# One decoder step: four gated FFNs, attention and retention mixers, adaptive normalisation

A Trainium2 kernel in raw Bass, and a series of changes to it. Each change is traced through the code, then its result is given.

The kernel runs six sublayers on one core: four gated FFNs, an attention and pooling mixer (`even_*`) and a retention mixer (`odd_*`), each between two `boundary` steps that normalise and, but for the last, modulate. Each float32 operand of `products` is split into a high and a low part (`WH`/`WL`, `HH`/`HL`, `GH`/`GL`), and `products` sums three matmul products per chunk into PSUM. Weights arrive as units in two alternating slots: a DMA fills `RAW`, ScalarE writes `WH`, VectorE writes `WL`, and `lo_done` and `unit_done` hand the slots back and forth. `PS[0]` and `PS[1]` hold unit results, `PS[2]` and `PS[3]` serve the sums of squares and the modulation blocks among other things. All engines run their own streams, and only counted semaphore waits order them; several tensors share bytes, such as `Y` with `HL` and `G32` with `SQ`.

## The inputs

The reference program's inputs, by name, type and shape:

~~~text
x_prompt: float32 [1, 512, 1024]
x_sample: float32 [8, 1, 1024]
c_prompt: float32 [1, 1024]
c_sample: float32 [8, 1024]
cache_k: float32 [1, 40, 128, 8, 64]
cache_v: float32 [1, 40, 128, 8, 64]
state_pool: float32 [1, 8, 15, 512]
state_ret: float32 [1, 8, 4, 256, 512]
page_table: int32 [8, 4]
w_ada: float32 [2, 1024, 9216]
b_ada: float32 [2, 9216]
norm_pre: float32 [2, 3, 1024]
norm_post: float32 [2, 3, 1024]
ffn_w_in: float32 [2, 2, 1024, 5632]
ffn_w_out: float32 [2, 2, 2816, 1024]
w_in_even: float32 [1, 1024, 2048]
sb_bias: float32 [1, 8]
pool_w: float32 [1, 4, 128, 128]
pool_scale: float32 [1, 512]
w_out_even: float32 [1, 1024, 1024]
w_in_odd: float32 [1, 1024, 6144]
w_out_odd: float32 [1, 2048, 1024]
~~~

## The kernel

This version passes the check below. Parts that the changes do not touch are left out, as marked.

~~~python
from contextlib import ExitStack
import concourse.bass as bass
from concourse import mybir
F32 = mybir.dt.float32
F32R = mybir.dt.float32r
I32 = mybir.dt.int32
ACT = mybir.ActivationFunctionType
ALU = mybir.AluOpType
AX = mybir.AxisListType
P = 128
DM = 1024
SEQ = 512
NS = 8
KC = DM // P
HP = SEQ // 2
HS = NS // 2
HT = HP + HS
FF = 2816
FC = FF // P
NB = 1 + NS
HEADS = 8
HD = 64
PAST = 512
PAGES = PAST // P
PHYS = 40
WINDOWS = (2, 4, 8, 16)
BUF = 15
RH = 4
RV = 512
VT = RV // P
EPS = 1e-6
W8 = 8 * P
W11 = 11 * P
PLAN = [("in0", 2 * FC, W8), ("out0", 16, W11), ("evin", 16, W8), ("evout", 8, W8),
        ("in1", 2 * FC, W8), ("out1", 16, W11), ("in2", 2 * FC, W8), ("out2", 16, W11),
        ("odin", 48, W8), ("odout", 16, W8), ("in3", 2 * FC, W8), ("out3", 16, W11)]
BASE, WIDTH = {}, []
# ... lines 38 to 40 left out
UNITS = len(WIDTH)
SUB = {"out0": 0, "evout": 1, "out1": 2, "out2": 3, "odout": 4, "out3": 5}
CHUNKS = 2 * 9 * KC
INPUTS = ["in0", "evin", "in1", "in2", "odin", "in3"]
CG = 32
GROUPS = CHUNKS // KC
# ... lines 47 to 57 left out
ADA = {n: ada_slots(b) for b, n in enumerate(INPUTS)}
def ada_at(name, i):
    return ADA[name][i] if i < len(ADA[name]) else []
def ada_loads(name, i):
    c0 = 24 * INPUTS.index(name) + 24
    end = c0 + 16 if name != "in3" else c0
    def reach(n):
        done = [c for step in ADA[name][:n] for what, c in step if what == "block"]
        return min(end, (done[-1] if done else c0 - 1) + 3)
    return range(reach(i - 1) if i else c0 + 1, reach(i))
def width(u):
    return WIDTH[u] if u < UNITS else 0
def decoder_step(nc, x_t, c_t, k_pages, v_pages, pool_past, ret_past, table, w_ada, b_ada, g_pre, g_post,
                 w_in, w_out, w_even, w_evout, w_odd, w_odout, bias_b, pool_w, pool_s, rope_c, rope_s, decay,
                 gammas, pool_r, y_t, k_t, v_t, pool_p, pool_n, ret_p, ret_n):
    with ExitStack() as ctx:
        def sem(name):
            return ctx.enter_context(nc.semaphore(name))
        top = [nc.sbuf_base + (-nc.sbuf_base) % 64]
        def at(name, shape, offset, dt=F32):
            return nc.alloc_sbuf_tensor_at(name, [P] + shape, dt, offset=offset)
        def size(shape):
            n = 4
            for d in shape:
                n *= d
            return n
        def sb(name, shape, dt=F32):
            t = at(name, shape, top[0], dt)
            top[0] += (size(shape) + 63) // 64 * 64
            return t
        X = sb("X", [KC, 2, HT])
        HH = sb("HH", [KC, 2, HT], F32R)
        low_at = top[0]
        HL = sb("HL", [KC, 2, HT], F32R)
        Y = at("Y", [KC, 2, HT], low_at)
        hi_at = low_at - size([KC, 2, HT])
        G_at = top[0]
        GH = sb("GH", [FC, 2, HT], F32R)
        GL = sb("GL", [FC, 2, HT], F32R)
        G_end = top[0]
        AFIRST = at("AFIRST", [16, W8], G_at)
        RAW = sb("RAW", [2, W11])
        WH = sb("WH", [2, W11], F32R)
        ads_at = top[0] + size([W8])
        WL = sb("WL", [2, W11], F32R)
        ADS = at("ADS", [2 * P], ads_at)
        AW = sb("AW", [2, W8])
        MOD = sb("MOD", [CHUNKS, NB])
        CS = at("CS", [KC, NB], G_at + size([16, W8]))
        CSP = sb("CSP", [KC, CG])
        SA1 = sb("SA1", [CHUNKS])
        SA2 = sb("SA2", [CHUNKS])
        ONES = sb("ONES", [P])
        ACC = sb("ACC", [2, HT])
        sq_at = top[0]
        SQ = sb("SQ", [2, 2, HT])
        sg_at = top[0]
        SG = sb("SG", [2, 2, HT])
        VAR = sb("VAR", [2, HT])
        RS = sb("RS", [2, HT])
        ns_at = top[0]
        NT = sb("NT", [2, HT])
        IDENT = sb("IDENT", [P])
        SR = sb("SR", [2, RV])
        assert top[0] <= nc.sbuf_usable_end, (top[0], nc.sbuf_usable_end)
        GAIN = at("GAIN", [96], ns_at)
        G32 = SQ
        g = G_at
        VF = at("VF", [4, SEQ], g)
        OH = at("OH", [KC, 2, HT], g, F32R)
        OL = at("OL", [KC, 2, HT], g + size([KC, 2, HT]), F32R)
        g += 2 * size([KC, 2, HT])
        QP = at("QP", [4, SEQ], g); g += size([4, SEQ])
        KP = at("KP", [4, SEQ], g); g += size([4, SEQ])
        VP = at("VP", [4, SEQ], g); g += size([4, SEQ])
        KV = at("KV", [2, PAGES, 4 * P], g); g += size([2, PAGES, 4 * P])
        QKVS = at("QKVS", [12, NS], g); g += size([12, NS])
        QB = at("QB", [4, NS, 2], g); g += size([4, NS, 2])
        BIAS = at("BIAS", [PAGES * NS * HEADS], g); g += size([256])
        TRI = at("TRI", [P], g); g += size([P])
        UP = at("UP", [4, 16 + SEQ], g); g += size([4, 16 + SEQ])
        US = at("US", [4, NS, 16], g); g += size([4, NS, 16])
        PWT = at("PWT", [4, P], g); g += size([4, P])
        RCP = at("RCP", [4, 16], g); g += size([4, 16])
        UD = at("UD", [4, NS], g); g += size([4, NS])
        OS = at("OS", [4, NS], g); g += size([4, NS])
        PSC = at("PSC", [4], g); g += 64
        PT = at("PT", [NS * PAGES], g, I32); g += size([32])
        assert g <= G_end, (g, G_end)
        LEN = [SEQ - P * j for j in range(4)]
        OFF = [sum(LEN[:j]) for j in range(4)]
        CAUSAL = sum(LEN)
        a = hi_at
        ZS = at("ZS", [2, CAUSAL], a); a += size([2, CAUSAL])
        SP = at("SP", [2, CAUSAL], a); a += size([2, CAUSAL])
        ZN = at("ZN", [3, 256], a); a += size([3, 256])
        OF = at("OF", [2, 2, HT], a); a += size([2, 2, HT])
        assert a <= G_at
        UA = at("UA", [4, 16 + SEQ], hi_at)
        UB = at("UB", [4, 16 + SEQ], hi_at + size([4, 16 + SEQ]))
        g = G_at
        O32 = at("O32", [16, 2, HT], g)
        OGL = at("OGL", [16, 2, HT], g, F32R)
        g += size([16, 2, HT])
        OGH = at("OGH", [16, 2, HT], g, F32R)
        QR = at("QR", [2, SEQ], g); g += size([2, SEQ])
        KR = at("KR", [2, SEQ], g); g += size([2, SEQ])
        QRS = at("QRS", [2, NS], g); g += size([2, NS])
        KRS = at("KRS", [2, NS], g); g += size([2, NS])
        PRD = at("PRD", [2, NS], g); g += size([2, NS])
        QKS = at("QKS", [3, NS], g); g += 128
        VSF = at("VSF", [4, NS], g); g += size([4, NS])
        VQ = at("VQ", [4, NS], g); g += size([4, NS])
        XS = at("XS", [2, 4, NS], g); g += size([2, 4, NS])
        KDEC = at("KDEC", [RH, 4], g); g += 64
        VR = at("VR", [4, RV], g); g += size([4, RV])
        KT = at("KT", [4, 2 * P], g); g += size([4, 2 * P])
        SGO = at("SGO", [4, 2, HT], g); g += size([4, 2, HT])
        OO = at("OO", [4, 2, HT], g)
        VFO = at("VFO", [4, 2, HT], g); g += size([4, 2, HT])
        SC = at("SC", [CAUSAL], g)
        RP = at("RP", [2, RV], g); g += size([CAUSAL])
        DEC = at("DEC", [SEQ], g); g += size([SEQ])
        COS = at("COS", [2, HT], g); g += size([2, HT])
        SIN = at("SIN", [2, HT], g); g += size([2, HT])
        TR = at("TR", [3, 2, HT], g); g += size([3, 2, HT])
        assert g <= G_end, (g, G_end)
        SEL = at("SEL", [NS, P], sq_at)
        VS = at("VS", [RV], ns_at)
        SR2 = at("SR2", [2, RV], sg_at)
        STATE = [SR[:, 0, :], SR[:, 1, :], SR2[:, 0, :], SR2[:, 1, :]]
        PS = [ctx.enter_context(nc.psum_tensor(f"PS{i}", [P, 2, 512], F32)) for i in range(4)]
        ST = PS[2]
        ADAP = PS[3]
# ... lines 192 to 197 left out
        sa_ok = sem("sa_ok")
        hi_done = sem("hi_done"); lo_done = sem("lo_done"); unit_done = sem("unit_done")
        ada_mm = sem("ada_mm"); ads_ready = sem("ads_ready"); ada_turned = sem("ada_turned")
        mod_part = sem("mod_part"); mod_ready = sem("mod_ready")
        gate_evac = sem("gate_evac"); up_evac = sem("up_evac"); gh_done = sem("gh_done"); gl_done = sem("gl_done")
        y_act = sem("y_act"); y_dve = sem("y_dve"); acc_step = sem("acc_step")
        sum_done = sem("sum_done"); var_ok = sem("var_ok"); ln_ok = sem("ln_ok"); exp_ok = sem("exp_ok")
        newton = sem("newton"); y_scaled = sem("y_scaled"); x_upd = sem("x_upd")
        sq_ready = sem("sq_ready"); sq_used = sem("sq_used")
        t_ready = sem("t_ready"); samp = sem("samp"); h32_ready = sem("h32_ready"); hh_ready = sem("hh_ready")
        h_ready = sem("h_ready")
        out_done = sem("out_done")
        y_out = sem("y_out")
# ... lines 211 to 221 left out
        oh_ready = sem("oh_ready"); ol_ready = sem("ol_ready")
        ident_ok = sem("ident_ok")
        EV = BASE["evin"]
        def even_sp(sp, load_unit, load_norm_chunks):
            load_unit("evin", 0, 0)
            load_unit("evin", 0, 1)
            load_norm_chunks(1)
            sp.wait_ge(h_ready, KC + 1)
            for dst, src in ((PWT[:], pool_w), (RCP[:], pool_r), (PSC[:], pool_s), (BIAS[:], bias_b),
                             (US[:, :, :, 0:BUF], pool_past), (PT[0:1, :], table)):
                sp.dma_start(dst, src).then_inc(ev_in, 16)
            for i in range(2, 16):
                load_unit("evin", i - i % 2, i % 2)
            for i in range(8):
                load_unit("evout", i - i % 2, i % 2)
        def even_pe(pe, products, ada_step):
            def scores_past(b):
                pe.wait_ge(qb_ready, 1)
                pe.wait_ge(kv_in[b % 2], 64 * (b // 2 + 1))
                for p in range(PAGES):
                    for t in range(4):
                        c = p * 64 + b * HEADS + 2 * t
                        last = nc.tensor.matmul(PS[2][:, 0, c:c + 2], KV[:, b % 2, p, t * P:(t + 1) * P],
                                                QB[:, t, b, :], start=True, stop=True)
                last.then_inc(kv_used, 1)
            def values_past(b):
                n = NS + b
                pe.wait_ge(kv_in[n % 2], 64 * (n // 2 + 1))
                for t in range(4):
                    for p in range(PAGES):
                        c = p * 64 + b * HEADS + 2 * t
                        last = nc.tensor.matmul(PS[3][:, 1, 64 + b * 8 + 2 * t:66 + b * 8 + 2 * t],
                                                KV[:, n % 2, p, t * P:(t + 1) * P], ZN[:, 2, c:c + 2],
                                                start=(p == 0), stop=(p == PAGES - 1))
                last.then_inc(kv_used, 1)
            for i in range(16):
                pe.wait_ge(lo_done, EV + i + 3)
                if i >= 2:
                    pe.wait_ge(ev_dve, i - 1)
                products(i % 2, i % 2, HH, HL, 0, KC, True, True, (h_ready, KC) if i == 0 else None)
                ada_step("evin", i)
                if 6 <= i < 14:
                    scores_past(i - 6)
            ada_step("evin", 16)
            pe.wait_ge(ident_ok, 3)
            pe.wait_ge(ev_act, 16)
            pe.wait_ge(ev_dve, 16)
            for i in range(4):
                for t in range(4):
                    last = nc.tensor.transpose(PS[i // 2][:, i % 2, t * P:(t + 1) * P],
                                               VF[:, t, i * P:(i + 1) * P], IDENT[:])
                last.then_inc(vt_done, 1)
            pe.wait_ge(zn_dve, 2)
            nc.tensor.matmul(PS[3][:, 0, 64:320], TRI[:], ZN[:, 1, :], start=True, stop=False)
            for p in range(1, PAGES):
                for q in range(p):
                    last = nc.tensor.matmul(PS[3][:, 0, 64 + 64 * q:128 + 64 * q], ONES[:],
                                            ZN[:, 1, 64 * p:64 * p + 64], start=False,
                                            stop=(p == PAGES - 1 and q == p - 1))
            last.then_inc(zn_sum, 1)
            pe.wait_ge(d_ready, 1)
            for g in range(4):
                nc.tensor.matmul(PS[2][:, 1, NS * g:NS * g + NS], PWT[:, g, :], UD[:, g, :],
                                 start=True, stop=True)
            for g in range(4):
                pe.wait_ge(vp_ready, g + 1)
                src = (UA, UB)[g % 2]
                nc.tensor.matmul(PS[g // 2][:, g % 2, 0:SEQ], PWT[:, g, :], src[:, g, 16:16 + SEQ],
                                 start=True, stop=True).then_inc(pool_mm, 1)
            def scores(h):
                t, r = h // 2, HD * (h % 2)
                for j in range(4):
                    n = 4 * h + j
                    if n >= 2:
                        pe.wait_ge(z_dve, n - 1)
                    nc.tensor.matmul(PS[0][:, j % 2, 0:LEN[j]], KP[r:r + HD, t, j * P:(j + 1) * P],
                                     QP[r:r + HD, t, j * P:SEQ], start=True, stop=True).then_inc(z_done, 1)
            pe.wait_ge(pool_evac, 4)
            scores(0)
# ... lines 301 to 329 left out
            for n in range(8):
                pe.wait_ge(lo_done, u0 + n + 3)
                pe.wait_ge(y_act, KC + n + 1)
                pe.wait_ge(y_dve, KC + n + 1)
                products(n % 2, n % 2, OH, OL, 0, KC, True, True)
        def halves(ap):
            return ap.rearrange("p (a b) -> p a b", a=2)
        def even_act(act, split_hi, evac_y, load_blocks):
            for i in range(16):
                u = EV + i + 2
                split_hi(u - u % 2, u % 2, width(u))
                act.wait_ge(unit_done, EV + i + 1)
                load_blocks("evin", i)
                dst = ((QP, KP, VF)[i // 4][:, i % 4, :] if i < 12 else UP[:, i % 4, 16:16 + SEQ])
# ... lines 344 to 350 left out
            def split_of(m, dst, cols):
                nc.scalar.activation(OH[:, dst, :, 0:cols], OF[:, m % 2, :, 0:cols], ACT.Copy).then_inc(oh_ready, 1)
# ... lines 353 to 454 left out
            def split_ol(m, seq, dst, cols):
                dve.wait_ge(oh_ready, seq + 1)
                nc.vector.tensor_tensor(OL[:, dst, :, 0:cols], OF[:, m % 2, :, 0:cols],
                                        OH[:, dst, :, 0:cols].bitcast(F32), ALU.subtract).then_inc(ol_ready, 1)
# ... lines 459 to 495 left out
        def even_pool(pool):
            def mask(h, ready, done):
                pool.wait_ge(ready, h + 1)
                for j in range(4):
                    m = SP[:, h % 2, OFF[j]:OFF[j] + P]
                    last = nc.gpsimd.affine_select(out=m, in_=m, pattern=[[1, P]], compare_op=ALU.is_gt, fill=0.0,
                                                   base=0, channel_multiplier=-1)
                last.then_inc(done, 1)
            page = {}
            def pages(n):
# ... lines 506 to 508 left out
                for p in range(PAGES):
                    at_ = n % NS * PAGES + p
                    row = pool.value_load(PT[0:1, at_:at_ + 1], min_val=0, max_val=PHYS - 1)
                    pool.dma_start(KV[:, n % 2, p, :], src[bass.ds(row, 1)].rearrange(
                        "o p n -> (o p) n")).then_inc(kv_in[n % 2], 16)
            pool.wait_ge(h_ready, KC + 1)
            nc.gpsimd.memset(TRI[:], 1.0).then_inc(ident_ok, 1)
            pool.wait_ge(ident_ok, 2)
# ... lines 517 to 548 left out
        OD = BASE["odin"]
        def head_unit(h, i):
            return OD + 12 * h + i
        def odd_sp(sp, load_unit, load_norm_chunks):
            for h in range(RH):
                for i in range(12):
                    load_unit("odin", 12 * h + i - i % 2, i % 2)
                    if i == 1 and h == 0:
                        load_norm_chunks(4)
                        sp.wait_ge(h_ready, 4 * KC + 1)
                        for dst, src in ((COS[:], rope_c), (SIN[:], rope_s), (KDEC[:], gammas)):
                            sp.dma_start(dst, src).then_inc(od_in, 16)
                    if i == 2:
                        if h:
                            sp.wait_ge(sc_ready, 4 * h)
                        sp.dma_start(DEC[:], decay[h]).then_inc(dec_in, 16)
            for i in range(16):
                load_unit("odout", i - i % 2, i % 2)
        def odd_pe(pe, products, ada_step):
            for h in range(RH):
                for i in range(12):
                    u = head_unit(h, i)
                    pe.wait_ge(lo_done, u + 3)
                    if i in (2, 4):
                        pe.wait_ge(turn_half, 2 * h + i // 2)
                    elif i in (3, 5):
                        pe.wait_ge(rot, 2 * h + i // 2)
                    elif i > 5:
                        pe.wait_ge(vg_evac, 8 * h + i - 5)
                    if h and i < 2:
                        pe.wait_ge(oo_act, 4 * h)
                    products(i % 2, i % 2, HH, HL, 0, KC, True, True, (h_ready, 4 * KC) if h + i == 0 else None)
                    if i % 2:
                        ada_step("odin", 6 * h + i // 2)
                    if 4 <= i < 8:
                        t = i - 4
                        pe.wait_ge(rot, 2 * h + 2)
                        if t:
                            pe.wait_ge(kt_evac, 4 * h + t)
                        for d in range(2):
                            last = nc.tensor.transpose(PS[2][:, 0, d * P:(d + 1) * P],
                                                       KR[:, d, t * P:(t + 1) * P], IDENT[:])
                        last.then_inc(kt_done, 1)
                    if i == 8:
                        pe.wait_ge(prd_ready, h + 1)
                        nc.tensor.matmul(PS[3][:, 1, 128:144], ONES[:], PRD[:].rearrange("p a b -> p (a b)"),
                                         start=True, stop=True)
                        pe.wait_ge(vsf_ready, h + 1)
                        pe.wait_ge(kt_evac, 4 * h + 4)
                        for t in range(4):
                            last = nc.tensor.transpose(PS[2][0:NS, 0, t * P:(t + 1) * P], VSF[:, t, :], IDENT[:])
                        last.then_inc(vs_done, 1)
                        pe.wait_ge(vs_ready, h + 1)
                    if i >= 8:
                        t = i - 8
                        pe.wait_ge(vr_evac, 4 * h + t) if 4 * h + t else None
                        for f in range(4):
                            last = nc.tensor.transpose(PS[2][:, 0, f * P:(f + 1) * P],
                                                       VFO[:, f, t // 2, (t % 2) * P:(t % 2 + 1) * P], IDENT[:])
                        last.then_inc(vr_done, 1)
                        for k in range(4):
                            n = 16 * h + 4 * t + k
                            b, d = n % 16 // 2, n % 2
                            if d == 0:
                                if n:
                                    pe.wait_ge(st_new, n)
                                nc.tensor.matmul(PS[2][:, 1, :], SEL[0:NS, b, :], VS[0:NS, :],
                                                 start=True, stop=True).then_inc(vb_done, 1)
                            pe.wait_ge(st_in[n % 4], 16 * (n // 4 + 1))
                            for e in range(4):
                                c = 64 + d * 32 + e * 8 + b
                                last = nc.tensor.matmul(PS[3][:, 1, c:c + 1], STATE[n % 4][:, e * P:(e + 1) * P],
                                                        QRS[:, d, b:b + 1], start=True, stop=True)
                            last.then_inc(cross_done, 1)
                pe.wait_ge(vg_evac, 8 * h + 8)
                for j in range(4):
                    for d in range(2):
                        last = nc.tensor.matmul(PS[j // 2][:, j % 2, 0:LEN[j]], KR[:, d, j * P:(j + 1) * P],
                                                QR[:, d, j * P:SEQ], start=(d == 0), stop=(d == 1))
                    last.then_inc(sc_done, 1)
# ... lines 629 to 657 left out
            for n in range(8):
                for half in range(2):
                    pe.wait_ge(lo_done, u0 + 2 * n + half + 3)
                    if half == 0:
                        pe.wait_ge(y_act, 4 * KC + n + 1)
# ... lines 663 to 665 left out
        def odd_act(act, split_hi, evac_y, rsqrt, counts, load_blocks):
            for h in range(RH):
                gamma = 1.0 - 2.0 ** (-5 - h)
                for i in range(12):
# ... lines 670 to 673 left out
                    if i >= 4:
                        act.wait_ge(unit_done, u - 1)
                        if i < 8:
                            nc.scalar.activation(VFO[:, i - 4], PS[i % 2][:, :, 0:HT], ACT.Copy).then_inc(vg_evac, 1)
# ... lines 678 to 707 left out
        def odd_dve(dve, split_lo, ada_evac, clear_acc, add_y, refine, counts):
# ... lines 709 to 734 left out
            for h in range(RH):
                gamma = 1.0 - 2.0 ** (-5 - h)
                for i in range(12):
                    u = head_unit(h, i) + 2
                    split_lo(u - u % 2, u % 2, width(u))
                    if i < 4:
                        if h + i == 0:
# ... lines 742 to 747 left out
                            last.then_inc(sel_ok, 1)
                        dve.wait_ge(unit_done, u - 1)
                        turn(i // 2, h, i)
                        if i == 3:
# ... lines 752 to 826 left out
        def odd_pool(pool):
            def state_in(n):
                pool.dma_start(STATE[n % 4], ret_past[n]).then_inc(st_in[n % 4], 16)
            pool.wait_ge(h_ready, 4 * KC + 1)
            for n in range(4):
                state_in(n)
# ... lines 833 to 852 left out
        def _(sp):
            def load_unit(name, i, s):
                src, first = unit_src[name]
                w = WIDTH[BASE[name]]
                row = src[first + i + s]
                u = BASE[name] + i
                sp.wait_ge(lo_done, u + s + 1)
                sp.dma_start(RAW[:, s, 0:w], row).then_inc(raw_in[s], 16)
            def load_norm_chunks(b):
                c0 = 16 + 24 * b
                for c in range(c0, c0 + KC + (b < 5)):
                    sp.wait_ge(ada_mm, c + 1)
                    sp.dma_start(AW[:, c % 2, :], w_ada[c]).then_inc(ada_in[c % 2], 16)
# ... lines 866 to 893 left out
            sp.wait_ge(y_out, 16 * KC)
        @block.tensor
        def _(pe):
            def ada_block(c, w):
                g, k = c // KC, c % KC
                if k == 0 and g:
                    pe.wait_ge(mod_ready, g)
                for j in range(4):
                    last = nc.tensor.matmul(ADAP[CG * j:CG * j + CG, 0, 0:2 * P], CSP[:, k, :],
                                            w[:, 2 * P * j:2 * P * j + 2 * P], start=(k == 0), stop=(k == KC - 1),
                                            tile_position=(0, CG * j))
                last.then_inc(ada_mm, 1)
            def ada_turn(g):
                pe.wait_ge(ident_ok, 1)
                pe.wait_ge(ads_ready, g + 1)
                for h in range(2):
                    last = nc.tensor.transpose(ADAP[:, 0, 2 * P + h * P:3 * P + h * P], ADS[:, h * P:h * P + P],
                                               IDENT[:])
                last.then_inc(ada_turned, 1)
            def chunk(c):
                pe.wait_ge(ada_in[c % 2], 16 * (c // 2 - 7))
                ada_block(c, AW[:, c % 2, :])
            def ada_step(name, i):
                for what, n in ada_at(name, i):
                    if what == "turn":
                        ada_turn(n)
                    else:
                        chunk(n)
            def products(s, pair, xh, xl, k0, n, first, last_k, per_chunk=None):
                for k in range(n):
                    if per_chunk is not None:
                        pe.wait_ge(per_chunk[0], per_chunk[1] + k + 1)
                    for t, (w, x) in enumerate(((WH, xh), (WH, xl), (WL, xh))):
                        for half in range(2):
                            last = nc.tensor.matmul(
                                PS[pair][:, half, 0:HT], w[:, s, k * P:(k + 1) * P], x[:, k0 + k, half, :],
                                start=(first and k == 0 and t == 0), stop=(last_k and k == n - 1 and t == 2))
                last.then_inc(unit_done, 1)
            def ffn(f):
                u0, o0 = BASE[f"in{f}"], BASE[f"out{f}"]
                sub = SUB[f"out{f}"]
                def body(i, first):
                    for s in range(2):
                        j = 2 * i + s
                        u = u0 + 2 * j
                        wait_h = (h_ready, KC * sub) if first and s == 0 else None
                        pe.wait_ge(lo_done, u + 3)
                        pe.wait_ge(gate_evac, FC * f + j + 1)
                        products(0, 0, HH, HL, 0, KC, True, True, wait_h)
                        pe.wait_ge(lo_done, u + 4)
                        pe.wait_ge(up_evac, FC * f + j + 2)
                        products(1, 1, HH, HL, 0, KC, True, True)
                        ada_step(f"in{f}", 2 * i + s)
                for i in range(11):
                    body(i, i == 0)
                pe.wait_ge(gl_done, FC * (f + 1))
                with pe.Fori(0, 4) as i:
                    for s in range(2):
                        n = 2 * i + s
                        pe.wait_ge(y_act, KC * sub + n + 1)
                        pe.wait_ge(y_dve, KC * sub + n + 1)
                        for half in range(2):
                            pe.wait_ge(lo_done, o0 + 4 * i + 2 * s + half + 3)
                            products(half, s, GH, GL, 11 * half, 11, half == 0, half == 1)
            def sum_squares(src, start, stop):
                for half in range(2):
                    last = nc.tensor.matmul(ST[:, half, 0:HT], ONES[:], src[:, half, :], start=start, stop=stop)
                return last
            def boundary(b):
                if b > 0:
                    pe.wait_ge(acc_step, 9 * b)
                    sum_squares(ACC[:], True, True).then_inc(sum_done, 1)
                if 0 < b < 6:
                    for c in range(KC // 2):
                        chunk(16 + 24 * b + c)
                if b < 6:
                    for c in range(KC):
                        pe.wait_ge(sq_ready, KC * b + c + 1)
                        last = sum_squares(SQ[:, c % 2], c == 0, c == KC - 1)
                        last.then_inc(sq_used, 1)
                if b == 0:
                    for c in range(16):
                        pe.wait_ge(first_in[c // 4], 16)
                        ada_block(c, AFIRST[:, c, :])
                        if c % KC == KC - 1:
                            ada_turn(c // KC)
                if b < 6:
                    for c in range(KC // 2 if b else 0, KC):
                        chunk(16 + 24 * b + c)
            pe.wait_ge(silu_c, 1)
            pe.wait_ge(const_ok, 1)
            boundary(0)
            ffn(0)
            boundary(1)
            even_pe(pe, products, ada_step)
            boundary(2)
            ffn(1)
            boundary(3)
            ffn(2)
            boundary(4)
            odd_pe(pe, products, ada_step)
            boundary(5)
            ffn(3)
            boundary(6)
        @block.scalar
        def _(act):
            def split_hi(i, s, w):
                if w:
                    act.wait_ge(unit_done, i + s - 1)
                    act.wait_ge(raw_in[s], 8 * i + 16)
                    nc.scalar.activation(WH[:, s, 0:w], RAW[:, s, 0:w], ACT.Copy).then_inc(hi_done, 1)
            def first_units():
                for s in range(2):
                    act.wait_ge(raw_in[s], 16)
                    nc.scalar.activation(WH[:, s, 0:W8], RAW[:, s, 0:W8], ACT.Copy).then_inc(hi_done, 1)
            def evac_y(n, pair, sub, u):
                act.wait_ge(acc_step, 9 * sub + n + 1)
                act.wait_ge(mod_ready, 3 * sub + 3)
                act.wait_ge(unit_done, u + 1)
                nc.scalar.activation(SQ[:, pair], PS[pair][:, :, 0:HT], ACT.Square)
                nc.scalar.activation(Y[:, n, :, 0:HP], PS[pair][:, :, 0:HP], ACT.Copy,
                                     scale=MOD[:, 24 * sub + 16 + n, 0:1]).then_inc(y_act, 1)
            def load_blocks(name, i):
                for c in ada_loads(name, i):
                    act.wait_ge(ada_mm, c + 1)
                    act.dma_start(AW[:, c % 2, :], w_ada[c]).then_inc(ada_in[c % 2], 16)
            def ffn(f):
                u0, o0 = BASE[f"in{f}"], BASE[f"out{f}"]
                sub = SUB[f"out{f}"]
                def body(i, widths):
                    for s in range(2):
                        j = 2 * i + s
                        u = u0 + 2 * j
                        split_hi(u + 2, 0, widths[2 * s])
                        act.wait_ge(up_evac, FC * f + j + 1)
                        act.wait_ge(unit_done, u + 1)
                        load_blocks(f"in{f}", 2 * i + s)
                        nc.scalar.activation(SG[:, s], PS[0][:, :, 0:HT], ACT.Silu).then_inc(gate_evac, 1)
                        split_hi(u + 2, 1, widths[2 * s + 1])
                        act.wait_ge(up_evac, FC * f + j + 3)
                        act.wait_ge(const_ok, 1)
                        nc.scalar.activation(GH[:, j], G32[:, s], ACT.Copy).then_inc(gh_done, 1)
                for i in range(10):
                    body(i, [W8] * 4)
                body(10, [W8, W8, W11, W11])
                def body_out(i, widths):
                    for s in range(2):
                        n = 2 * i + s
                        u = o0 + 2 * n
                        split_hi(u + 2, 0, widths[2 * s])
                        split_hi(u + 2, 1, widths[2 * s + 1])
                        evac_y(n, s, sub, u + 1)
                with act.Fori(0, 3) as i:
                    body_out(i, [W11] * 4)
                nxt = width(o0 + 16)
                body_out(3, [W11, W11, nxt, nxt])
            def rsqrt(r):
                act.wait_ge(var_ok, r + 1)
                nc.scalar.activation(RS[:], VAR[:], ACT.Ln).then_inc(ln_ok, 1)
                act.wait_ge(ln_ok, r + 1)
                nc.scalar.activation(RS[:], RS[:], ACT.Exp, scale=-0.5).then_inc(exp_ok, 1)
            def boundary(b, counts):
                if b > 0:
                    rsqrt(counts["r"]); counts["r"] += 1
                if b < 6:
                    for c in range(KC):
                        if b > 0:
                            act.wait_ge(x_upd, KC * (b - 1) + c + 1)
                        if KC * b + c >= 2:
                            act.wait_ge(sq_used, KC * b + c - 1)
                        if b == 0 and c == 0:
                            act.wait_ge(x_in, 16)
                        nc.scalar.activation(SQ[:, c % 2], X[:, c], ACT.Square).then_inc(sq_ready, 1)
                    rsqrt(counts["r"]); counts["r"] += 1
                    if b == 0:
                        first_units()
                    act.wait_ge(mod_ready, 3 * b + 2)
                    for c in range(KC):
                        act.wait_ge(t_ready, KC * b + c + 1)
                        nc.scalar.activation(Y[:, c, :, 0:HP], Y[:, c, :, 0:HP], ACT.Identity,
                                             bias=MOD[:, 24 * b + c, 0:1],
                                             scale=MOD[:, 24 * b + 8 + c, 0:1]).then_inc(h32_ready, 1)
                    for c in range(KC):
                        act.wait_ge(samp, 2 * b + 2)
                        act.wait_ge(h32_ready, KC * b + c + 1)
                        nc.scalar.activation(HH[:, c], Y[:, c], ACT.Copy).then_inc(hh_ready, 1)
            counts = {"r": 0}
            act.wait_ge(c_in, 16)
# ... lines 1082 to 1097 left out
        def _(dve):
            def split_lo(i, s, w):
                if w:
                    dve.wait_ge(hi_done, i + s + 1)
                    nc.vector.tensor_tensor(WL[:, s, 0:w], RAW[:, s, 0:w], WH[:, s, 0:w].bitcast(F32),
                                            ALU.subtract).then_inc(lo_done, 1)
            def fill_mod(g):
                dve.wait_ge(ada_turned, g + 1)
# ... lines 1106 to 1112 left out
            def evac_rows(g):
                dve.wait_ge(ada_mm, KC * g + KC + 2)
                nc.vector.tensor_copy(ADS[:], ADAP[:, 0, 0:2 * P]).then_inc(ads_ready, 1)
            def ada_evac(name, i):
                for what, n in ada_at(name, i):
                    if what == "turn":
                        fill_mod(n)
                    elif n % KC == KC - 1:
                        evac_rows(n // KC)
            def clear_acc(sub):
                if sub:
                    dve.wait_ge(sum_done, sub)
                nc.vector.memset(ACC[:], 0.0).then_inc(acc_step, 1)
            def add_y(n, pair, sub):
                dve.wait_ge(y_act, KC * sub + n + 3)
                dve.wait_ge(mod_ready, 3 * sub + 3)
                nc.vector.tensor_tensor(
                    Y[:, n, :, HP:HT], PS[pair][:, :, HP:HT],
                    MOD[:, 24 * sub + 16 + n, 1:NB].rearrange("p (a b) -> p a b", a=2),
                    ALU.mult).then_inc(y_dve, 1)
                dve.wait_ge(acc_step, 9 * sub + n + 1)
                nc.vector.tensor_tensor(ACC[:], ACC[:], SQ[:, pair], ALU.add).then_inc(acc_step, 1)
            def ffn(f):
                u0, o0 = BASE[f"in{f}"], BASE[f"out{f}"]
                sub = SUB[f"out{f}"]
                def body(i, widths):
                    for s in range(2):
                        j = 2 * i + s
                        u = u0 + 2 * j
                        split_lo(u + 2, 0, widths[2 * s])
                        split_lo(u + 2, 1, widths[2 * s + 1])
                        dve.wait_ge(gate_evac, FC * f + j + 2)
                        dve.wait_ge(unit_done, u + 2)
                        nc.vector.tensor_tensor(G32[:, s], SG[:, s], PS[1][:, :, 0:HT],
                                                ALU.mult).then_inc(up_evac, 1)
                        ada_evac(f"in{f}", 2 * i + s)
                        dve.wait_ge(gh_done, FC * f + j + 1)
                        nc.vector.tensor_tensor(GL[:, j], G32[:, s], GH[:, j].bitcast(F32),
                                                ALU.subtract).then_inc(gl_done, 1)
                for i in range(10):
                    body(i, [W8] * 4)
                body(10, [W8, W8, W11, W11])
                clear_acc(sub)
                def body_out(i, widths):
                    for s in range(2):
                        n = 2 * i + s
                        u = o0 + 2 * n
                        split_lo(u + 2, 0, widths[2 * s])
                        split_lo(u + 2, 1, widths[2 * s + 1])
                        add_y(n, s, sub)
                with dve.Fori(0, 3) as i:
                    body_out(i, [W11] * 4)
                nxt = width(o0 + 16)
                body_out(3, [W11, W11, nxt, nxt])
            def variance(r, src, scale, eps):
                nc.vector.tensor_scalar(VAR[:], src, scale, eps, ALU.mult, ALU.add).then_inc(var_ok, 1)
            def refine(r):
                dve.wait_ge(exp_ok, r + 1)
                nc.vector.scalar_tensor_tensor(NT[:], RS[:], -0.5, VAR[:], ALU.mult, ALU.mult).then_inc(newton, 1)
                dve.wait_ge(newton, 3 * r + 1)
                nc.vector.tensor_tensor(NT[:], NT[:], RS[:], ALU.mult).then_inc(newton, 1)
                dve.wait_ge(newton, 3 * r + 2)
                nc.vector.scalar_tensor_tensor(RS[:], NT[:], 1.5, RS[:], ALU.add, ALU.mult).then_inc(newton, 1)
                dve.wait_ge(newton, 3 * r + 3)
            def boundary(b, counts):
                if b > 0:
                    r = counts["r"]; counts["r"] += 1
                    dve.wait_ge(sum_done, b)
                    variance(r, ST[:, :, 0:HT], 1.0 / DM, EPS)
                    refine(r)
                    for c in range(KC + 1):
                        if c < KC:
                            nc.vector.tensor_tensor(Y[:, c], Y[:, c], RS[:], ALU.mult).then_inc(y_scaled, 1)
                        if c > 0:
                            dve.wait_ge(y_scaled, KC * (b - 1) + c)
                            nc.vector.tensor_tensor(X[:, c - 1], X[:, c - 1], Y[:, c - 1],
                                                    ALU.add).then_inc(x_upd, 1)
                if b < 6:
                    r = counts["r"]; counts["r"] += 1
                    dve.wait_ge(sq_used, KC * (b + 1))
                    variance(r, ST[:, :, 0:HT], 1.0 / DM, EPS)
                    refine(r)
                    if b == 0:
                        dve.wait_ge(x_in, 16)
                    for c in range(KC):
                        nc.vector.tensor_tensor(Y[:, c], X[:, c], RS[:], ALU.mult).then_inc(t_ready, 1)
                    if b == 0:
                        for g in range(2):
                            evac_rows(g)
                            fill_mod(g)
                        for s in range(2):
                            split_lo(0, s, W8)
                    dve.wait_ge(mod_ready, 3 * b + 2)
                    dve.wait_ge(t_ready, KC * (b + 1))
                    for half in range(2):
                        cols = slice(1 + HS * half, 1 + HS * (half + 1))
                        ys = Y[:, :, half, HP:HT]
                        last = nc.vector.tensor_tensor(ys, ys, MOD[:, 24 * b + 8:24 * b + 16, cols], ALU.mult)
                    last.then_inc(samp, 1)
                    dve.wait_ge(samp, 2 * b + 1)
                    for half in range(2):
                        cols = slice(1 + HS * half, 1 + HS * (half + 1))
                        ys = Y[:, :, half, HP:HT]
                        last = nc.vector.tensor_tensor(ys, ys, MOD[:, 24 * b:24 * b + 8, cols], ALU.add)
                    last.then_inc(samp, 1)
                    dve.wait_ge(samp, 2 * b + 2)
                    for c in range(KC):
                        dve.wait_ge(hh_ready, KC * b + c + 1)
                        nc.vector.tensor_tensor(HL[:, c], Y[:, c], HH[:, c].bitcast(F32),
                                                ALU.subtract).then_inc(h_ready, 1)
                    evac_rows(3 * b + 2)
            nc.vector.memset(CSP[:], 0.0)
# ... lines 1225 to 1269 left out
_F = 4
def kernel(x_prompt, x_sample, c_prompt, c_sample, cache_k, cache_v, state_pool, state_ret, page_table, w_ada,
# ... lines 1272 to 1276 left out
    def np_(a):
        return np.asarray(a)
    def tokens(prompt, sample):
        k = prompt.shape[0] // P
        out = np.concatenate([prompt.reshape(k, P, 2, HP), sample.reshape(k, P, 2, HS)], axis=3)
        return out.transpose(1, 0, 2, 3)
    def units(w, ks, order=None):
        k, n = w.shape
        t = w.reshape(k // (ks * P), ks, P, n // P, P).transpose(3, 0, 2, 1, 4)
        if order is not None:
            t = t[order]
        return t.reshape(-1, P, ks * P)
# ... lines 1289 to 1308 left out
    arrays = {
# ... lines 1310 to 1326 left out
        "bias_b": np.broadcast_to(np.tile(np_(sb_bias)[0], PAGES * NS)[None], (P, 256)),
# ... lines 1328 to 1339 left out
    args = [nc.dram_tensor(n, a.shape, mybir.dt.from_np(a.dtype), kind="ExternalInput").ap() for n, a in arrays.items()]
    args += [nc.dram_tensor(f"out_{n}", shape, F32, kind="ExternalOutput").ap() for n, shape in outs.items()]
# ... lines 1342 to 1360 left out
~~~

## The check

Each version is built for the chip and then run in the instruction-level simulator with its race detector on. The run must end, and the outputs must be finite and agree with the reference within bounds. A version can fail by a data race (a PSUM bank conflict among them), a semaphore race, a deadlock, NaN or inf, wrong values, a read of memory that it has not written, or a refusal by the build. The simulator fills memory that was never written with NaN and refuses most reads of bytes that still belong to an earlier tile.

## Change 1, to the kernel above

This one passes the check and is taken as given; some later changes start from it.

~~~diff
--- before.py
+++ after.py
@@ -929,6 +929,17 @@
                                 PS[pair][:, half, 0:HT], w[:, s, k * P:(k + 1) * P], x[:, k0 + k, half, :],
                                 start=(first and k == 0 and t == 0), stop=(last_k and k == n - 1 and t == 2))
                 last.then_inc(unit_done, 1)
+            def products_two(b):
+                for k in range(KC):
+                    pe.wait_ge(h_ready, KC * b + k + 1)
+                    for s in range(2):
+                        for t, (w, x) in enumerate(((WH, HH), (WH, HL), (WL, HH))):
+                            for half in range(2):
+                                last = nc.tensor.matmul(
+                                    PS[s][:, half, 0:HT], w[:, s, k * P:(k + 1) * P], x[:, k, half, :],
+                                    start=(k == 0 and t == 0), stop=(k == KC - 1 and t == 2))
+                        if k == KC - 1:
+                            last.then_inc(unit_done, 1)
             def ffn(f):
                 u0, o0 = BASE[f"in{f}"], BASE[f"out{f}"]
                 sub = SUB[f"out{f}"]
~~~

## Change 2, on top of change 1

~~~diff
--- before.py
+++ after.py
@@ -234,7 +234,7 @@
                 load_unit("evin", i - i % 2, i % 2)
             for i in range(8):
                 load_unit("evout", i - i % 2, i % 2)
-        def even_pe(pe, products, ada_step):
+        def even_pe(pe, products, products_two, ada_step):
             def scores_past(b):
                 pe.wait_ge(qb_ready, 1)
                 pe.wait_ge(kv_in[b % 2], 64 * (b // 2 + 1))
@@ -255,10 +255,13 @@
                                                 start=(p == 0), stop=(p == PAGES - 1))
                 last.then_inc(kv_used, 1)
             for i in range(16):
-                pe.wait_ge(lo_done, EV + i + 3)
+                if i == 0:
+                    pe.wait_ge(lo_done, EV + 4)
+                    products_two(1)
                 if i >= 2:
+                    pe.wait_ge(lo_done, EV + i + 3)
                     pe.wait_ge(ev_dve, i - 1)
-                products(i % 2, i % 2, HH, HL, 0, KC, True, True, (h_ready, KC) if i == 0 else None)
+                    products(i % 2, i % 2, HH, HL, 0, KC, True, True)
                 ada_step("evin", i)
                 if 6 <= i < 14:
                     scores_past(i - 6)
@@ -564,10 +567,17 @@
                         sp.dma_start(DEC[:], decay[h]).then_inc(dec_in, 16)
             for i in range(16):
                 load_unit("odout", i - i % 2, i % 2)
-        def odd_pe(pe, products, ada_step):
+        def odd_pe(pe, products, products_two, ada_step):
             for h in range(RH):
                 for i in range(12):
                     u = head_unit(h, i)
+                    if h + i == 0:
+                        pe.wait_ge(lo_done, OD + 4)
+                        products_two(4)
+                    if h == 0 and i < 2:
+                        if i % 2:
+                            ada_step("odin", 0)
+                        continue
                     pe.wait_ge(lo_done, u + 3)
                     if i in (2, 4):
                         pe.wait_ge(turn_half, 2 * h + i // 2)
@@ -996,13 +1006,13 @@
             boundary(0)
             ffn(0)
             boundary(1)
-            even_pe(pe, products, ada_step)
+            even_pe(pe, products, products_two, ada_step)
             boundary(2)
             ffn(1)
             boundary(3)
             ffn(2)
             boundary(4)
-            odd_pe(pe, products, ada_step)
+            odd_pe(pe, products, products_two, ada_step)
             boundary(5)
             ffn(3)
             boundary(6)
~~~

The change has `even_pe` and `odd_pe` compute their first two units together through `products_two`, after one wait for both weight slots. Two things are to be checked: whether `lo_done` can reach `EV + 4` and `OD + 4` before either unit has raised `unit_done`, and whether the skipped iterations keep the `unit_done` count and the `ada_step` order that the other engines wait on.

`split_lo` raises `lo_done` once per unit, and the wait for a single unit `u` is `u + 3`, so `EV + 4` stands for units `EV` and `EV + 1` both split. Their splits are in `ffn(0)`: `body_out(3, [W11, W11, nxt, nxt])` at n = 7 has u = o0 + 14, and its second `split_hi` waits for `unit_done` at o0 + 16. That is `EV`, a count of earlier units only. `ffn(2)` does the same ahead of `OD`. Neither wait needs a unit of its own pair.

`products_two` raises `unit_done` at k = 7, behind the last matmul of slot 0 and then of slot 1. Matmuls complete in program order (the Trainium skill, "TensorE: Matmul & The Clock Gate"), so `EV + 1` and `EV + 2` still name finished units. `evin` still calls `ada_step` at 0, then 1; `odin` runs two units, then `ada_step("odin", 0)` at i = 1.

Each chunk waits for `h_ready` at 9 to 16 or 33 to 40. The four sums occupy four separate 2 KiB banks, released by `acc_step` at 9 * b in `boundary`.

Verdict: it passes the check.

Result: the version passed the check.

## Change 3, on top of change 2

~~~diff
--- before.py
+++ after.py
@@ -587,7 +587,7 @@
                         pe.wait_ge(vg_evac, 8 * h + i - 5)
                     if h and i < 2:
                         pe.wait_ge(oo_act, 4 * h)
-                    products(i % 2, i % 2, HH, HL, 0, KC, True, True, (h_ready, 4 * KC) if h + i == 0 else None)
+                    products(i % 2, i % 2, HH, HL, 0, KC, True, True)
                     if i % 2:
                         ada_step("odin", 6 * h + i // 2)
                     if 4 <= i < 8:
@@ -957,24 +957,34 @@
                     for s in range(2):
                         j = 2 * i + s
                         u = u0 + 2 * j
-                        wait_h = (h_ready, KC * sub) if first and s == 0 else None
+                        if first and s == 0:
+                            pe.wait_ge(lo_done, u + 4)
+                            pe.wait_ge(gate_evac, FC * f + 1)
+                            pe.wait_ge(up_evac, FC * f + 2)
+                            products_two(sub)
+                            ada_step(f"in{f}", 0)
+                            continue
                         pe.wait_ge(lo_done, u + 3)
                         pe.wait_ge(gate_evac, FC * f + j + 1)
-                        products(0, 0, HH, HL, 0, KC, True, True, wait_h)
+                        products(0, 0, HH, HL, 0, KC, True, True)
                         pe.wait_ge(lo_done, u + 4)
                         pe.wait_ge(up_evac, FC * f + j + 2)
                         products(1, 1, HH, HL, 0, KC, True, True)
                         ada_step(f"in{f}", 2 * i + s)
                 for i in range(11):
                     body(i, i == 0)
-                pe.wait_ge(gl_done, FC * (f + 1))
                 with pe.Fori(0, 4) as i:
                     for s in range(2):
                         n = 2 * i + s
+                        if s == 0:
+                            pe.wait_ge(gate_evac, FC * (f + 1) + 1)
+                        else:
+                            pe.wait_ge(up_evac, FC * (f + 1) + 2)
                         pe.wait_ge(y_act, KC * sub + n + 1)
                         pe.wait_ge(y_dve, KC * sub + n + 1)
                         for half in range(2):
                             pe.wait_ge(lo_done, o0 + 4 * i + 2 * s + half + 3)
+                            pe.wait_ge(gl_done, FC * f + 11 * (half + 1))
                             products(half, s, GH, GL, 11 * half, 11, half == 0, half == 1)
             def sum_squares(src, start, stop):
                 for half in range(2):
~~~

The change starts each `ffn` with `products_two`, replaces the full `gl_done` wait before the output loop by waits inside it, and drops an `h_ready` argument in `odd_pe`. Two things are to be checked: whether each output half reads only `GH` and `GL` chunks that its `gl_done` count covers, and whether `PS[0]` and `PS[1]` are evacuated before the first output products overwrite them.

`products(half, s, GH, GL, 11 * half, 11, half == 0, half == 1)` reads chunks 0 to 10 for half 0 and 11 to 21 for half 1. VectorE raises `gl_done` once per `GL[:, j]`, 22 times per `ffn`, and its queue is strict FIFO (the Trainium skill, "PSUM — Partial Sum Buffer"). The count `FC * f + 11` covers `GL` 0 to 10, and `FC * f + 22` covers all 22. Each of these writes has waited for `gh_done` at `FC * f + j + 1`, so the `GH` chunks are covered too.

`PS[0]` last held gate 21 and `PS[1]` up 21. Outputs with s = 0 write `PS[0]` after `gate_evac` at `FC * (f + 1) + 1`, which includes the 22nd `Silu`. Outputs with s = 1 write `PS[1]` after `up_evac` at `FC * (f + 1) + 2`, the 22nd `G32` product. Both are evacuated.

The opening pair waits for `lo_done` at `u + 4`; unit `u + 1` is split after `unit_done` at `u`, before the pair. `products_two(sub)` waits for `h_ready` chunk by chunk. In `odd_pe`, `h + i == 0` never reaches the edited call.

Verdict: it passes the check.

Result: the version passed the check.

## Change 4, on top of change 2

~~~diff
--- before.py
+++ after.py
@@ -255,13 +255,10 @@
                                                 start=(p == 0), stop=(p == PAGES - 1))
                 last.then_inc(kv_used, 1)
             for i in range(16):
-                if i == 0:
-                    pe.wait_ge(lo_done, EV + 4)
-                    products_two(1)
+                pe.wait_ge(lo_done, EV + i + 3)
                 if i >= 2:
-                    pe.wait_ge(lo_done, EV + i + 3)
                     pe.wait_ge(ev_dve, i - 1)
-                    products(i % 2, i % 2, HH, HL, 0, KC, True, True)
+                products(i % 2, i % 2, HH, HL, 0, KC, True, True, (h_ready, KC) if i == 0 else None)
                 ada_step("evin", i)
                 if 6 <= i < 14:
                     scores_past(i - 6)
@@ -587,7 +584,7 @@
                         pe.wait_ge(vg_evac, 8 * h + i - 5)
                     if h and i < 2:
                         pe.wait_ge(oo_act, 4 * h)
-                    products(i % 2, i % 2, HH, HL, 0, KC, True, True, (h_ready, 4 * KC) if h + i == 0 else None)
+                    products(i % 2, i % 2, HH, HL, 0, KC, True, True)
                     if i % 2:
                         ada_step("odin", 6 * h + i // 2)
                     if 4 <= i < 8:
@@ -957,24 +954,34 @@
                     for s in range(2):
                         j = 2 * i + s
                         u = u0 + 2 * j
-                        wait_h = (h_ready, KC * sub) if first and s == 0 else None
+                        if first and s == 0:
+                            pe.wait_ge(lo_done, u + 4)
+                            pe.wait_ge(gate_evac, FC * f + 1)
+                            pe.wait_ge(up_evac, FC * f + 2)
+                            products_two(sub)
+                            ada_step(f"in{f}", 0)
+                            continue
                         pe.wait_ge(lo_done, u + 3)
                         pe.wait_ge(gate_evac, FC * f + j + 1)
-                        products(0, 0, HH, HL, 0, KC, True, True, wait_h)
+                        products(0, 0, HH, HL, 0, KC, True, True)
                         pe.wait_ge(lo_done, u + 4)
                         pe.wait_ge(up_evac, FC * f + j + 2)
                         products(1, 1, HH, HL, 0, KC, True, True)
                         ada_step(f"in{f}", 2 * i + s)
                 for i in range(11):
                     body(i, i == 0)
-                pe.wait_ge(gl_done, FC * (f + 1))
                 with pe.Fori(0, 4) as i:
                     for s in range(2):
                         n = 2 * i + s
+                        if s == 0:
+                            pe.wait_ge(gate_evac, FC * (f + 1) + 1)
+                        else:
+                            pe.wait_ge(up_evac, FC * (f + 1) + 2)
                         pe.wait_ge(y_act, KC * sub + n + 1)
                         pe.wait_ge(y_dve, KC * sub + n + 1)
                         for half in range(2):
                             pe.wait_ge(lo_done, o0 + 4 * i + 2 * s + half + 3)
+                            pe.wait_ge(gl_done, FC * f + 11 * (half + 1))
                             products(half, s, GH, GL, 11 * half, 11, half == 0, half == 1)
             def sum_squares(src, start, stop):
                 for half in range(2):
~~~

The change returns `even_pe` to single-unit `products` calls, starts each `ffn` with `products_two`, and moves the `gl_done` wait into the output loop by halves. Two things are to be checked: whether the first two `evin` units follow the `h_ready` and `lo_done` counts for their operands, and whether the output products start only after `PS[0]`, `PS[1]` and the needed `GL` chunks are released.

At i = 0 `even_pe` waits for `lo_done` at `EV + 3`, the split of unit `EV`, and `products` takes `(h_ready, KC)`, so chunk k waits for 8 + k + 1, that is 9 to 16. `boundary(0)` brings `h_ready` to 8 and the eight `HL` writes of `boundary(1)` bring it to 16, each behind `hh_ready` for the matching `HH` chunk. At i = 1 the wait is `EV + 4` for the second slot, and the unit stands behind the wait for 16 in the same stream. Both units read finished operands.

Take f = 0 for the outputs. The s = 0 outputs wait for `gate_evac` at 23, one above the 22 gates, as the per-gate wait `FC * f + j + 1` is one above j. The s = 1 outputs wait for `up_evac` at 24, in step with `FC * f + j + 2`. Half 0 waits for `gl_done` at 11 and reads chunks 0 to 10; half 1 waits for 22 and reads 11 to 21. The 22nd `Silu` and `G32` product need `unit_done` at 43 and 44, input units only, so `PS[0]`, `PS[1]` and the chunks are released without a circle. In `odd_pe` the first pair still runs through `products_two(4)`, so the argument dropped there was already `None`.

Verdict: it passes the check.

Result: the version passed the check.

## Change 5, on top of change 2

~~~diff
--- before.py
+++ after.py
@@ -957,24 +957,34 @@
                     for s in range(2):
                         j = 2 * i + s
                         u = u0 + 2 * j
-                        wait_h = (h_ready, KC * sub) if first and s == 0 else None
+                        if first and s == 0:
+                            pe.wait_ge(lo_done, u + 4)
+                            pe.wait_ge(gate_evac, FC * f + 1)
+                            pe.wait_ge(up_evac, FC * f + 2)
+                            products_two(sub)
+                            ada_step(f"in{f}", 0)
+                            continue
                         pe.wait_ge(lo_done, u + 3)
                         pe.wait_ge(gate_evac, FC * f + j + 1)
-                        products(0, 0, HH, HL, 0, KC, True, True, wait_h)
+                        products(0, 0, HH, HL, 0, KC, True, True)
                         pe.wait_ge(lo_done, u + 4)
                         pe.wait_ge(up_evac, FC * f + j + 2)
                         products(1, 1, HH, HL, 0, KC, True, True)
                         ada_step(f"in{f}", 2 * i + s)
                 for i in range(11):
                     body(i, i == 0)
-                pe.wait_ge(gl_done, FC * (f + 1))
                 with pe.Fori(0, 4) as i:
                     for s in range(2):
                         n = 2 * i + s
+                        if s == 0:
+                            pe.wait_ge(gate_evac, FC * (f + 1) + 1)
+                        else:
+                            pe.wait_ge(up_evac, FC * (f + 1) + 2)
                         pe.wait_ge(y_act, KC * sub + n + 1)
                         pe.wait_ge(y_dve, KC * sub + n + 1)
                         for half in range(2):
                             pe.wait_ge(lo_done, o0 + 4 * i + 2 * s + half + 3)
+                            pe.wait_ge(gl_done, FC * f + 11 * (half + 1))
                             products(half, s, GH, GL, 11 * half, 11, half == 0, half == 1)
             def sum_squares(src, start, stop):
                 for half in range(2):
~~~

The change computes the first gate and up units of each `ffn` together through `products_two` and splits the `gl_done` wait between the halves of the output loop. Two things are to be checked: whether `lo_done`, `gate_evac` and `up_evac` reach their awaited counts before the first pair has run, and whether `evac_y` writes `SQ` only after the last reads of `G32`, which shares its bytes.

At j = 0 the pair waits for `gate_evac` at `FC * f + 1`, `up_evac` at `FC * f + 2` and `lo_done` at `u + 4`. The version it starts from awaited the first before gate 0 and the other two before up 0. The j = 0 `G32` product waits for `unit_done` at `u + 2`, which needs up 0, so it never fed that `up_evac` count. The split of unit `u + 1` waits at most for `unit_done` at `u`, units before the pair, and `body` itself starts its splits at `u + 2`. All three counts are reached before the pair runs.

`G32 = SQ`, and its readers are the `GH` copy on ScalarE and the `GL` subtraction on VectorE, the latter behind `gh_done`. `evac_y(n, s, sub, u + 1)` for n = 0 waits for `unit_done` at o0 + 2, which includes half 1. That half waited for `gl_done` at `FC * f + 22`, the completion of all 22 subtractions. The `Square` into `SQ` thus follows every read of `G32`. Half 0 alone starts earlier, on chunks 0 to 10, and writes only `PS[0]`, after `gate_evac` at `FC * (f + 1) + 1`.

Verdict: it passes the check.

Result: the version passed the check.

## Change 6, on top of change 1

~~~diff
--- before.py
+++ after.py
@@ -577,7 +577,7 @@
                         pe.wait_ge(vg_evac, 8 * h + i - 5)
                     if h and i < 2:
                         pe.wait_ge(oo_act, 4 * h)
-                    products(i % 2, i % 2, HH, HL, 0, KC, True, True, (h_ready, 4 * KC) if h + i == 0 else None)
+                    products(i % 2, i % 2, HH, HL, 0, KC, True, True)
                     if i % 2:
                         ada_step("odin", 6 * h + i // 2)
                     if 4 <= i < 8:
~~~

The change removes the conditional `(h_ready, 4 * KC)` argument from the `products` call in `odd_pe`, while `products_two` stays without a caller. Two things are to be checked: whether each matmul of the first `odin` unit is ordered after the writes of the `HH` and `HL` chunks it reads, and whether its first write of `PS[0]` follows the last evacuation from the preceding `ffn`.

For h = 0 and i = 0 `products` now gets `per_chunk` as `None`, so the one wait in `odd_pe` ahead of these matmuls is `pe.wait_ge(lo_done, u + 3)`, a count of weight splits that `ffn(2)` already makes in `body_out(3, [W11, W11, nxt, nxt])`. `Y = at("Y", [KC, 2, HT], low_at)` lies on the bytes of `HL`. In `boundary(4)` VectorE waits for `sq_used` at 40, runs `variance` and `refine`, then writes `Y[:, c]` from `X[:, c]` and `RS[:]`. TensorE, past the same sums of squares, runs four chunks and enters `odin`: two matmuls on `HH[:, 0]`, then two on `HL[:, 0]`. Those reads do not wait for `h_ready` at 33, and `sq_used` holds the `Y` write only behind the sums. The read of `HL` and the write of `Y` are unordered.

`PS[0]` is sound: `boundary(4)` waits for `acc_step` at 36, and each `ACC` addition follows `y_act` and VectorE's own read of the bank. The operands decide. While `refine` still awaits `exp_ok`, the unit can consume `HH` from the preceding boundary and old `Y` bytes, so a chip is harmed too.

Verdict: it fails with a data race.

Result: the version failed with a data race.

~~~text
RaceCondition: Single-core race (core 0)
WRITE(Y_52) without proper synchronization with prior op READ(HL_51) which is PE instruction #11686, but this WRITE is only synchronized with PE instructions through #11667.
Prior Instruction I-10773 :  PE Matmult out=[dt.float32@PS0_set:[[1024, 128], [1, 260]]] in=[dt.float32r@HL_51_set:[[4160, 128], [1, 260]], dt.float32r@WH_57_set:[[2816, 128], [1, 128]]] start_tensor_calc=False stop_tensor_calc=False tile_size=(128, 128) tile_position=(0, 0) 
Current Instruction I-22038 : DVE TensorTensor wait:S[newton]>=27 out=[dt.float32@Y_52_set:[[4160, 128], [1, 520]]] in=[dt.float32@X_49_set:[[4160, 128], [1, 520]], dt.float32@RS_71_set:[[520, 128], [1, 520]]] op=AluOpType.mult  update:S[t_ready]++1
~~~
